# A change to a kernel

A Trainium2 kernel in Tile. Each change is traced through the code before it is run; then its result is given, and at the end why.

## The inputs

From the reference program:

~~~python
D_MODEL = 1024
BATCH = 1
SEQ = 1024
DEPTH = 1
SB_HEADS = 8
SB_HEAD_DIM = 128
SB_WIDTH = SB_HEADS * SB_HEAD_DIM
SB_BLOCK = 128
GDN_HEADS = 8
GDN_HEAD_DIM = 128
GDN_WIDTH = GDN_HEADS * GDN_HEAD_DIM
GDN_CONV = 4
GDN_CHUNK = 64
PEER_HEADS = 8
PEER_N_KEYS = 128
PEER_N_EXPERTS = PEER_N_KEYS * PEER_N_KEYS
PEER_D_KEY = 256
PEER_HALF = PEER_D_KEY // 2
PEER_TOPK = 16
PEER_TOKEN_BLOCK = 128
IN_WIDTH = 3 * SB_WIDTH + 3 * GDN_WIDTH + GDN_WIDTH + 2 * GDN_HEADS + 2 * D_MODEL
EPS = 1e-6
kernel_name = "hybrid_stickbreak_gdn_peer_block"
_drawn_inputs = setup_inputs
def setup_inputs(seed: int = 0) -> dict:
    key = jax.random.key(seed)
    ks = jax.random.split(key, 20)
    f32 = jnp.float32
    nrm = lambda k, shape, scale: jax.random.normal(k, shape, f32) * scale
    gain = lambda k, shape: 1.0 + 0.02 * jax.random.normal(k, shape, f32)
    dt = jnp.exp(jax.random.uniform(ks[7], (DEPTH, GDN_HEADS), f32, np.log(1e-3), np.log(1e-1)))
    return {
        "x": jax.random.normal(ks[0], (BATCH, SEQ, D_MODEL), f32),
        "mix_norm_w": gain(ks[1], (DEPTH, D_MODEL)),
        "w_in": nrm(ks[2], (DEPTH, D_MODEL, IN_WIDTH), D_MODEL ** -0.5),
        "sb_q_norm_w": gain(ks[3], (DEPTH, SB_HEAD_DIM)),
        "sb_k_norm_w": gain(ks[4], (DEPTH, SB_HEAD_DIM)),
        "gdn_conv_w": nrm(ks[5], (DEPTH, GDN_CONV, 3 * GDN_WIDTH), GDN_CONV ** -0.5),
        "gdn_a_log": jnp.log(jax.random.uniform(ks[6], (DEPTH, GDN_HEADS), f32, 1.0, 16.0)),
        "gdn_dt_bias": dt + jnp.log(-jnp.expm1(-dt)),
        "gdn_out_norm_w": gain(ks[8], (DEPTH, GDN_HEAD_DIM)),
        "w_branch_sb": nrm(ks[9], (DEPTH, SB_WIDTH, D_MODEL), SB_WIDTH ** -0.5),
        "w_branch_gdn": nrm(ks[10], (DEPTH, GDN_WIDTH, D_MODEL), GDN_WIDTH ** -0.5),
        "w_out": nrm(ks[11], (DEPTH, D_MODEL, D_MODEL), D_MODEL ** -0.5),
        "ffn_norm_w": gain(ks[12], (DEPTH, D_MODEL)),
        "peer_w_q": nrm(ks[13], (DEPTH, D_MODEL, PEER_HEADS * PEER_D_KEY), D_MODEL ** -0.5),
        "peer_keys1": nrm(ks[14], (DEPTH, PEER_HEADS, PEER_N_KEYS, PEER_HALF), PEER_HALF ** -0.5),
        "peer_keys2": nrm(ks[15], (DEPTH, PEER_HEADS, PEER_N_KEYS, PEER_HALF), PEER_HALF ** -0.5),
        "peer_u": nrm(ks[16], (DEPTH, PEER_N_EXPERTS, D_MODEL), D_MODEL ** -0.5),
        "peer_v": nrm(ks[17], (DEPTH, PEER_N_EXPERTS, D_MODEL), PEER_TOPK ** -0.5),
    }
def setup_inputs(seed=0):
    import zlib
    import numpy as np
    out = dict(_drawn_inputs(seed))
    spreads = {}
    factors = {'mix_norm_w': 2.896,
     'sb_q_norm_w': 7.777,
     'sb_k_norm_w': 7.49,
     'gdn_out_norm_w': 4.96,
     'ffn_norm_w': 24.874}
    for name, (base, spread) in spreads.items():
        noise = np.random.default_rng([zlib.crc32(name.encode()), seed]).standard_normal(out[name].shape)
        drawn = base * np.exp(spread * noise) if base else spread * noise
        out[name] = __import__('jax').numpy.asarray(drawn.astype(out[name].dtype))
    for name, factor in factors.items():
        out[name] = (out[name] * factor).astype(out[name].dtype)
    return out
~~~

## The kernel

This version passes the check below. Parts that the changes do not touch are left out, as marked.

~~~python
from contextlib import ExitStack, contextmanager
import numpy as np
import concourse.bass as bass
import concourse.tile as tile
from concourse import mybir
F32 = mybir.dt.float32
F32R = mybir.dt.float32r
BF16 = mybir.dt.bfloat16
I32 = mybir.dt.int32
U32 = mybir.dt.uint32
AF = mybir.ActivationFunctionType
OP = mybir.AluOpType
AX = mybir.AxisListType
PSUM = bass.MemoryType.PSUM
DRAM = bass.MemoryType.DRAM
P = 128
D = 1024
S = 1024
H = 8
TH = 512
NTB = TH // P
GT = 32
KD = D // P
CB = 256
EPS = 1e-6
PACE = dict(sb=1.1, gdn=1.8, logits=2.5, merge=4.0, out=1.5, route=1.0, table=0, dense=5.0)
NEG = -1e30
C_Q, C_K, C_V = 0, 1024, 2048
C_GQ, C_GK, C_GV, C_GZ = 3072, 4096, 5120, 6144
C_BA = 7168
C_GS, C_GG = 7184, 8208
class Block:
    def __init__(self, tc, ins, out):
        self.tc, self.nc, self.i, self.out, self.tok, self.turn = tc, tc.nc, ins, out, 0, 0
        self.rows, self.due = None, 0.0
    @contextmanager
    def later(self, n):
        self.tc.cur_priority += n
        yield
        self.tc.cur_priority -= n
    def acts(self, ins):
        self.tc.stamp_issue_order_token(ins.ins, f"acttab{self.tok}")
    def back_to_exp(self):
        self.acts(self.nc.scalar.preload_act_table_set("natural_log_exp_and_others"))
        self.tok += 1
    def split(self, hi, lo, src, scale=None):
        nc = self.nc
        if scale is None:
            nc.scalar.copy(hi, src)
            nc.vector.tensor_tensor(lo, src, hi.bitcast(F32), op=OP.subtract)
        else:
            nc.scalar.activation(hi, src, AF.Copy, scale=scale)
            nc.vector.scalar_tensor_tensor(lo, src, scale, hi.bitcast(F32), op0=OP.mult, op1=OP.subtract)
    def mm3(self, out, l, r, first, last):
        mm = self.nc.tensor.matmul
        mm(out, l[0], r[0], start=first, stop=False)
        mm(out, l[0], r[1], start=False, stop=False)
        mm(out, l[1], r[0], start=False, stop=last)
    def rsqrt(self, out, x, pool, n):
        nc = self.nc
        a = pool.tile([P, n], F32, name="rs_a")
        nc.scalar.activation(a, x, AF.Ln)
        nc.scalar.activation(a, a, AF.Exp, scale=-0.5)
        b = pool.tile([P, n], F32, name="rs_b")
        nc.vector.tensor_tensor(b, a, a, op=OP.mult)
        nc.vector.tensor_tensor(b, b, x, op=OP.mult)
        nc.vector.tensor_scalar(b, b, -0.5, 1.5, op0=OP.mult, op1=OP.add)
        nc.vector.tensor_tensor(out, a, b, op=OP.mult)
    def load_w(self, src, c0, n=CB):
        hi = self.wp.tile([P, KD, n], F32R, name="w_hi")
        lo = self.wp.tile([P, KD, n], F32R, name="w_lo")
        for k0 in range(0, KD, 4):
            raw = self.wraw.tile([P, 4, n], F32, name="w_raw")
            self.nc.sync.dma_start(raw, src[k0 * P:(k0 + 4) * P, c0:c0 + n].rearrange("(k p) n -> p k n", p=P))
            for k in range(k0, k0 + 4, 2):
                self.split(hi[:, k:k + 2], lo[:, k:k + 2], raw[:, k - k0:k - k0 + 2])
        return hi, lo
    def pzt(self, shape):
        self.turn ^= 1
        return self.pz.tile(shape, F32, name=f"pz{self.turn}")
    def proj_T(self, out, w, x, j):
        for k in range(KD):
            self.mm3(out, [a[:, k, j * P:(j + 1) * P] for a in w], [a[:, k] for a in x], k == 0, k == KD - 1)
    def proj_N(self, out, w, x, tb):
        for k in range(KD):
            self.mm3(out, [a[:, k, tb * P:(tb + 1) * P] for a in x], [a[:, k] for a in w], k == 0, k == KD - 1)
    def consts(self, cp, cg, cm, tp):
        nc, i = self.nc, self.i
        jp = tp.tile([P, P], I32, name="jp")
        nc.gpsimd.iota(jp, pattern=[[1, P]], base=0, channel_multiplier=-1)
        self.ident = cp.tile([P, P], F32, name="ident")
        nc.vector.tensor_scalar(self.ident, jp, 0.0, None, op0=OP.is_equal)
        self.identr = cm.tile([P, P], F32R, name="identr")
        nc.vector.tensor_scalar(self.identr, jp, 0.0, None, op0=OP.is_equal)
        self.strict = cm.tile([P, P], BF16, name="strict")
        nc.vector.tensor_scalar(self.strict, jp, 0.0, None, op0=OP.is_gt)
        self.tri_incl = cm.tile([P, P], F32, name="tri_incl")
        nc.vector.tensor_scalar(self.tri_incl, jp, 0.0, None, op0=OP.is_ge)
        self.neg_excl = cm.tile([P, P], BF16, name="neg_excl")
        nc.vector.tensor_scalar(self.neg_excl, jp, 0.0, NEG, op0=OP.is_lt, op1=OP.mult)
        self.negr_strict = cm.tile([P, P], F32R, name="negr_strict")
        nc.vector.tensor_scalar(self.negr_strict, jp, 0.0, NEG, op0=OP.is_le, op1=OP.mult)
        self.ntri = cm.tile([P, P], F32R, name="ntri")
        nc.vector.tensor_scalar(self.ntri, jp, 0.0, -1.0, op0=OP.is_le, op1=OP.mult)
        self.nones = cm.tile([P, P], F32R, name="nones")
        nc.vector.tensor_scalar(self.nones, jp, 1000.0, -1.0, op0=OP.is_le, op1=OP.mult)
        self.ones = cm.tile([P, P], F32, name="ones")
        nc.vector.memset(self.ones, 1.0)
        pp = tp.tile([P, P], I32, name="pp")
        nc.gpsimd.iota(pp, pattern=[[0, P]], base=0, channel_multiplier=1)
        jj = tp.tile([P, P], I32, name="jj")
        nc.gpsimd.iota(jj, pattern=[[1, P]], base=0, channel_multiplier=0)
        pq = tp.tile([P, 1], I32, name="pq")
        nc.vector.tensor_copy(pq, pp[:, 0:1])
        jj0 = tp.tile([P, P], I32, name="jj0")
# ... lines 116 to 118 left out
        for l in range(7):
            m = cm.tile([P, P], BF16, name=f"lev{l}")
            nc.vector.tensor_single_scalar(jj, pp, l, op=OP.logical_shift_right)
            nc.vector.tensor_scalar(m, jj, 1.0, -1.0, op0=OP.is_equal, op1=OP.mult)
            nc.vector.tensor_tensor(m, m, self.strict, op=OP.mult)
            self.lev.append(m)
        def col(name, src, n):
            t = cm.tile([P, n], F32, name=name)
            nc.sync.dma_start(t, src)
            return t
        self.qw = col("qw", i["sb_q_norm_w"].rearrange("o p -> p o"), 1)
        nc.vector.tensor_scalar(self.qw, self.qw, float(P) ** -0.5, None, op0=OP.mult)
        self.kw = col("kw", i["sb_k_norm_w"].rearrange("o p -> p o"), 1)
        self.gow = col("gow", i["gdn_out_norm_w"].rearrange("o p -> p o"), 1)
        self.convw = cm.tile([P, 4, 24], F32, name="convw")
        for t in range(4):
            nc.sync.dma_start(self.convw[:, t], i["gdn_conv_w"][0, t].rearrange("(k p) -> p k", p=P))
        self.dtb = cm.tile([P, H], F32, name="dtb")
        nc.sync.dma_start(self.dtb, i["gdn_dt_bias"].to_broadcast([P, H]))
        self.nega = cm.tile([P, H], F32, name="nega")
        nc.sync.dma_start(self.nega, i["gdn_a_log"].to_broadcast([P, H]))
        nc.scalar.activation(self.nega, self.nega, AF.Exp)
        nc.vector.tensor_scalar(self.nega, self.nega, -1.0, None, op0=OP.mult)
        it = tp.tile([P, 16], I32, name="it16")
        nc.gpsimd.iota(it, pattern=[[1, 16]], base=0, channel_multiplier=0)
        self.iota16 = cp.tile([P, 16], F32, name="iota16")
        nc.vector.tensor_copy(self.iota16, it)
        rows = tp.tile([P, 4], F32, name="rows")
        pf = tp.tile([P, 1], F32, name="pf")
# ... lines 148 to 151 left out
        pm = tp.tile([P, 1], I32, name="pm")
        nc.vector.tensor_single_scalar(pm, pq, 31, op=OP.bitwise_and)
        nc.vector.tensor_copy(pf, pm)
        it3 = tp.tile([P, GT], I32, name="it32")
        nc.gpsimd.iota(it3, pattern=[[1, GT]], base=0, channel_multiplier=0)
        self.sel = cg.tile([P, GT], F32, name="sel")
        nc.vector.tensor_copy(self.sel, it3)
        nc.vector.tensor_scalar(self.sel, self.sel, pf, None, op0=OP.is_equal)
        jc = tp.tile([P, P], F32, name="jc")
        nc.vector.tensor_scalar(jc, jj0, -64.0, None, op0=OP.add)
        self.selv = cg.tile([P, P], F32, name="selv")
# ... lines 163 to 166 left out
        it2 = tp.tile([P, P], I32, name="it128")
        nc.gpsimd.iota(it2, pattern=[[1, P]], base=0, channel_multiplier=0)
        self.iota128 = cp.tile([P, P], F32, name="iota128")
        nc.vector.tensor_copy(self.iota128, it2)
        self.ef = {b: [cg.tile([P, P], F32, name=f"ef{b}_{t}") for t in range(2)] for b in self.dense_blks}
        self.gate = [(cg if b in self.ef else cp).tile([P, P], F32, name=f"gate{b}") for b in range(S // P)]
        self.expert = {b: cp.tile([P, P], I32, name=f"expert{b}") for b in range(S // P) if b not in self.ef}
        self.state = cm.tile([P, H, P], F32, name="state")
        nc.vector.memset(self.state, 0.0)
        self.halo = cm.tile([P, 24, 3], F32, name="halo")
        nc.vector.memset(self.halo, 0.0)
    def norm_in(self, half, hx, pool):
        nc = self.nc
        wrow = pool.tile([P, D], F32, name="mixw")
        nc.sync.dma_start(wrow, self.i["mix_norm_w"].to_broadcast([P, D]))
        for tb in range(NTB):
            t0 = half * TH + tb * P
            x = pool.tile([P, D], F32, name="xin", bufs=2)
            nc.sync.dma_start(x, self.i["x"][0, t0:t0 + P, :])
            self.norm_T(hx, x, wrow, tb, pool)
    def sb_qk(self, hx, pair, col):
        nc, pool = self.nc, self.pj
        w = self.load_w(self.i["w_in"][0], col + pair * CB)
        ss = pool.tile([P, NTB, 2], F32, name="qk_ss")
        junk = pool.tile([P, P], F32, name="qk_junk", bufs=1)
        nat = pool.tile([P, 2, NTB, P], F32, name="pj")
        for tb in range(NTB):
            if tb % 2 == 0:
                ps2 = self.pmm.tile([P, 2, 2, P], F32, name="mm")
# ... lines 196 to 203 left out
        r = pool.tile([P, NTB, 2], F32, name="qk_r")
        self.rsqrt(r.rearrange("p a b -> p (a b)"), ssf, pool, NTB * 2)
        for tb in range(NTB):
            for h in range(2):
                nc.scalar.activation(nat[:, h, tb], nat[:, h, tb], AF.Copy, scale=r[:, tb, h:h + 1])
        return nat
    def sb_qk_T(self, nat, wcol, o):
        nc = self.nc
        for h in range(2):
            ps = self.pmm.tile([P, NTB, P], F32, name="mm")
            for tb in range(NTB):
                nc.tensor.transpose(ps[:, tb], nat[:, h, tb], self.ident)
            nc.scalar.activation(o[:, h], ps.rearrange("p a b -> p (a b)"), AF.Copy, scale=wcol)
    def sb_v(self, hx, pair, v):
        w = self.load_w(self.i["w_in"][0], C_V + pair * CB)
        for tb in range(NTB):
            if tb % 2 == 0:
                ps2 = self.pmm.tile([P, 2, CB], F32, name="mm")
            self.proj_N(ps2[:, tb % 2], w, hx, tb)
            if tb % 2 == 1:
                self.nc.scalar.copy(v[:, tb - 1:tb + 1], ps2)
    def sb_attend(self, half, head, q, kts, vs):
        nc, pool, mm = self.nc, self.ch, self.nc.tensor.matmul
        nb = len(kts)
        po = self.pc.tile([P, TH], F32, name="pc")
        pc = self.pc.tile([P, TH], F32, name="pc")
        for j in reversed(range(nb)):
# ... lines 231 to 235 left out
            pz = self.pzt([P, TH])
            mm(pz[:, c0:], kts[j], q[:, c0:], start=True, stop=True)
            t = pool.tile([P, TH], F32, name="sb_t", bufs=3)
            nc.scalar.activation(t[:, c0:], pz[:, c0:], AF.Abs)
            nc.scalar.activation(t[:, c0:], t[:, c0:], AF.Exp, scale=-1.0)
            nc.scalar.activation(t[:, c0:], t[:, c0:], AF.Ln, bias=1.0)
            nc.vector.scalar_tensor_tensor(t[:, c0:], pz[:, c0:], 0.0, t[:, c0:], op0=OP.max, op1=OP.add)
            if diag:
                nc.vector.tensor_tensor(t[:, c0:d1], t[:, c0:d1], self.strict, op=OP.mult)
            hi = pool.tile([P, TH], F32R, name="sb_hi", bufs=3)
            lo = pool.tile([P, TH], F32R, name="sb_lo", bufs=3)
# ... lines 247 to 251 left out
            a = pool.tile([P, TH], F32, name="sb_a", bufs=3)
# ... lines 253 to 263 left out
        o = pool.tile([P, TH], F32, name="sb_a", bufs=3)
        nc.scalar.copy(o, po)
        nc.sync.dma_start(self.o_sb[half][head], o)
    def sb_proj(self, half, hx, pair):
        nc = self.nc
        B = self.qkv.tile([P, 8, TH], F32, name="qkv")
# ... lines 270 to 280 left out
    def sb_pair(self, half, pair, kqv):
        nc = self.nc
        k, q, v = kqv
        for h in range(2):
            kts = [k[:, h, j * P:(j + 1) * P] for j in range(NTB)]
            vs = [v[:, j, h * P:(h + 1) * P] for j in range(NTB)]
            if half:
                ko = self.ch.tile([P, TH], F32, name="ko", bufs=2)
                nc.sync.dma_start(ko, self.k_old[pair][:, h])
                vo = self.ch.tile([P, NTB, P], F32, name="vo", bufs=2)
# ... lines 291 to 294 left out
    def mixers(self, half, hx):
        tp = lambda name, bufs: self.tc.tile_pool(name=name, bufs=bufs, reuse_waits="tile")
        with self.tc.tile_pool(name="pj", bufs=2, side="right", reuse_waits="tile") as self.pj, tp("qkv", 2) as self.qkv, \
                tp("gg", 1) as gg:
            nxt = self.sb_proj(half, hx, 0)
            with tp("sc", 2) as self.ch:
                for pair in range(H // 2):
                    cur = nxt
                    with self.later(2000):
                        if pair < H // 2 - 1:
                            nxt = self.sb_proj(half, hx, pair + 1)
                        else:
                            G = self.gdn_gates(half, hx, gg)
                            nxt = self.gdn_proj(half, hx, 0)
                    self.sb_pair(half, pair, cur)
            with tp("gc", 2) as self.ch:
                for pair in range(H // 2):
                    cur = nxt
# ... lines 313 to 319 left out
    def gdn_gates(self, half, hx, pool):
# ... lines 321 to 323 left out
        ps = self.pmm.tile([P, TH], F32, name="mm")[0:16]
        for k in range(KD):
            self.mm3(ps, [a[:, k] for a in w], [a[:, k] for a in hx], k == 0, k == KD - 1)
        bT = self.pj.tile([P, 2 * TH], F32, name="pj")[0:16, 0:TH]
        nc.scalar.copy(bT, ps)
        ps = self.pmm.tile([P, NTB, 16], F32, name="mm")
        for tb in range(NTB):
            nc.tensor.transpose(ps[:, tb], bT[:, tb * P:(tb + 1) * P], self.ident[0:16, 0:16])
        t = lambda nm: pool.tile([P, NTB, H], F32, name=nm)
        f = lambda a: a.rearrange("p a b -> p (a b)")
        a, e, beta, g = t("g_a"), t("g_e"), t("g_beta"), t("g_g")
        nc.scalar.activation(beta, ps[:, :, 0:H], AF.Exp, scale=-1.0)
        nc.vector.tensor_scalar(beta, beta, 1.0, None, op0=OP.add)
        nc.vector.reciprocal(beta, beta)
        nc.vector.tensor_tensor(a, ps[:, :, H:16], self.dtb[:, None, :].to_broadcast([P, NTB, H]), op=OP.add)
        nc.scalar.activation(e, a, AF.Abs)
        nc.scalar.activation(e, e, AF.Exp, scale=-1.0)
        nc.scalar.activation(e, e, AF.Ln, bias=1.0)
        nc.vector.scalar_tensor_tensor(a, a, 0.0, e, op0=OP.max, op1=OP.add)
        nc.vector.tensor_tensor(g, a, self.nega[:, None, :].to_broadcast([P, NTB, H]), op=OP.mult)
        ps2 = self.pmm.tile([P, 2, n], F32, name="mm")
        nc.tensor.matmul(ps2[:, 0], self.tri_incl, f(g), start=True, stop=True)
        nc.tensor.matmul(ps2[:, 1], self.ones, f(g), start=True, stop=True)
        G = {"beta": beta}
        G["gc"], G["ngc"], G["wk"], G["eg"], G["egl"] = t("gc"), t("ngc"), t("wk"), t("eg"), t("egl")
        nc.vector.tensor_copy(f(G["gc"]), ps2[:, 0])
        nc.vector.tensor_scalar(f(G["ngc"]), ps2[:, 0], -1.0, None, op0=OP.mult)
        nc.vector.tensor_tensor(f(G["wk"]), ps2[:, 1], f(G["gc"]), op=OP.subtract)
        nc.scalar.activation(f(G["wk"]), f(G["wk"]), AF.Exp)
        nc.scalar.activation(f(G["eg"]), f(G["gc"]), AF.Exp)
        nc.scalar.activation(f(G["egl"]), ps2[:, 1], AF.Exp)
        G["neg_eg"] = t("neg_eg")
        nc.vector.tensor_scalar(f(G["neg_eg"]), f(G["eg"]), -1.0, None, op0=OP.mult)
        return G
    def gdn_proj(self, half, hx, pair):
        nc, pool = self.nc, self.pj
        B = self.qkv.tile([P, 8, TH], F32, name="qkv")
        for n, col in enumerate((C_GQ, C_GK, C_GV, C_GZ)):
            w = self.load_w(self.i["w_in"][0], col + pair * CB)
            for h in range(2):
                ps = self.pmm.tile([P, TH], F32, name="mm")
# ... lines 365 to 368 left out
                else:
                    blk = n * H + pair * 2 + h
                    x = pool.tile([P, 2 * TH], F32, name="pj")[:, 0:3 + TH]
# ... lines 372 to 374 left out
                    cw = lambda t: self.convw[:, t, blk:blk + 1]
                    nc.scalar.activation(y, ps, AF.Copy, scale=cw(3))
                    for t in range(3):
                        nc.vector.scalar_tensor_tensor(y, x[:, t:t + TH], cw(t), y, op0=OP.mult, op1=OP.add)
# ... lines 379 to 381 left out
    def gdn_head(self, half, head, G, r):
        nc, pool, mm = self.nc, self.ch, self.nc.tensor.matmul
        qT, kT, vT, sz = r["q"], r["k"], r["v"], r["z"]
        f = lambda a: a.rearrange("p a b -> p (a b)")
        tb_sl = lambda a, c: a[:, c * P:(c + 1) * P]
        col = lambda nm, c: G[nm][:, c, head:head + 1]
        W = lambda nm, **kw: pool.tile([P, NTB, P], F32, name=nm, **kw)
        pg = lambda: self.pz.tile([P, NTB, P], F32, name=f"pz{head % 2}")
        pn = pg()
        pn2 = f(pn)[:, 0:8]
        for a, src in enumerate((qT, kT)):
            sq = W("g_TN").rearrange("p a b -> p (a b)")
            nc.scalar.activation(sq, src, AF.Square)
            for c in range(NTB):
                mm(pn2[:, a * 4 + c:a * 4 + c + 1], tb_sl(sq, c), self.ones[:, 0:1], start=True, stop=True)
        T = lambda nm: pool.tile([P, NTB], F32, name=nm)
        nrm = pool.tile([P, 8], F32, name="g_nrm")
        nc.vector.tensor_scalar(nrm, pn2, EPS, None, op0=OP.add)
        tq, tk = nrm[:, 0:4], nrm[:, 4:8]
        rk, rho, r2, br2, brr = T("g_rk"), T("g_rho"), T("g_r2"), T("g_br2"), None
        self.rsqrt(rk, tk, pool, NTB)
        nc.vector.tensor_tensor(rho, rk, tk, op=OP.mult)
        nc.vector.reciprocal(r2, tk)
        nc.vector.tensor_tensor(br2, r2, G["beta"][:, :, head], op=OP.mult)
        px = pg()
        for c in range(NTB):
            mm(px[:, c], col("gc", c).to_broadcast([P, P]), self.ident, start=True, stop=True)
        dec = W("g_dec")
        nc.vector.tensor_tensor(dec, px, self.neg_excl[:, None, :].to_broadcast([P, NTB, P]), op=OP.add)
        for c in range(NTB):
            nc.scalar.activation(dec[:, c], dec[:, c], AF.Exp, bias=col("ngc", c))
        pk = pg()
        for c in range(NTB):
            mm(pk[:, c], tb_sl(kT, c), tb_sl(kT, c), start=True, stop=True)
        MT = W("g_MT")
        for c in range(NTB):
            nc.vector.scalar_tensor_tensor(MT[:, c], pk[:, c], br2[:, c:c + 1], dec[:, c], op0=OP.mult, op1=OP.mult)
        M = W("g_M")
        p3 = pg()
        for c in range(NTB):
            nc.tensor.transpose(p3[:, c], MT[:, c], self.ident)
        nc.scalar.copy(M, p3)
        lev = lambda l: self.lev[l][:, None, :].to_broadcast([P, NTB, P])
        X, TT = MT, W("g_TT")
        nc.vector.tensor_tensor(X, MT, lev(0), op=OP.mult)
        nc.vector.tensor_tensor(TT, X, self.ident[:, None, :].to_broadcast([P, NTB, P]), op=OP.add)
        TN = W("g_TN")
        X = X[:, 0:2].rearrange("p c d -> p (c d)").rearrange("p (c d) -> p c d", c=NTB)
        for l in range(1, 7):
# ... lines 431 to 434 left out
            for c in range(NTB):
                nc.tensor.transpose(p4[:, c], TT[:, c], self.ident)
            nc.scalar.copy(TN, p4)
            p5 = pg()[:, 0:2].rearrange("p c d -> p (c d)").rearrange("p (c d) -> p c d", c=NTB)
            for c in range(NTB):
                mm(p5[:, c], M[:, c], odd(TT[:, c]), start=True, stop=True)
            n = lev.shape[1]
            r4 = lambda a: a.rearrange("p c (b s) -> p c b s", s=1 << l)
            nc.vector.tensor_tensor(r4(X), r4(p5), lev[:, None].to_broadcast([P, NTB, n, 1 << l]), op=OP.mult)
            p6 = pg()[:, 0:2].rearrange("p c d -> p (c d)").rearrange("p (c d) -> p c d", c=NTB)
            for c in range(NTB):
                mm(p6[:, c], TN[:, c], X[:, c], start=True, stop=True)
            to = odd(f(TT))
            nc.vector.tensor_tensor(to, cmp(p6), to, op=OP.add)
            self.gather("gdn")
        pq = pg()
        for c in range(NTB):
            mm(pq[:, c], tb_sl(kT, c), tb_sl(qT, c), start=True, stop=True)
        at = W("g_at", bufs=1)
        nc.vector.tensor_tensor(at, pq, dec, op=OP.mult)
        kn, vn = W("g_kn", bufs=1), W("g_vn", bufs=1)
        p1 = pg()
        for c in range(NTB):
            nc.tensor.transpose(p1[:, c], tb_sl(kT, c), self.ident)
        for c in range(NTB):
            nc.scalar.activation(kn[:, c], p1[:, c], AF.Copy, scale=col("wk", c))
        p2 = pg()
        for c in range(NTB):
            nc.tensor.transpose(p2[:, c], tb_sl(vT, c), self.ident)
        for c in range(NTB):
            nc.scalar.activation(vn[:, c], p2[:, c], AF.Copy, scale=rho[:, c:c + 1])
        St = self.state[:, head]
        o = dec
        for c in range(NTB):
            ps = self.pc.tile([P, 2, P], F32, name="pc")
            mm(ps[:, 0], tb_sl(kT, c), St, start=True, stop=True)
            mm(ps[:, 1], tb_sl(qT, c), St, start=True, stop=True)
            R = pool.tile([P, P], F32, name="g_R")
            nc.vector.scalar_tensor_tensor(R, ps[:, 0], col("neg_eg", c), vn[:, c], op0=OP.mult, op1=OP.add)
            o1 = pool.tile([P, P], F32, name="g_o1")
            nc.scalar.activation(o1, ps[:, 1], AF.Copy, scale=col("eg", c))
            ps = self.pc.tile([P, P], F32, name="pc")
            mm(ps, TT[:, c], R, start=True, stop=True)
            u = pool.tile([P, P], F32, name="g_u")
            nc.scalar.activation(u, ps, AF.Copy, scale=br2[:, c:c + 1])
            ps = self.pc.tile([P, 2, P], F32, name="pc")
            mm(ps[:, 0], kn[:, c], u, start=True, stop=True)
            mm(ps[:, 1], at[:, c], u, start=True, stop=True)
            nc.vector.scalar_tensor_tensor(St, St, col("egl", c), ps[:, 0], op0=OP.mult, op1=OP.add)
            nc.vector.tensor_tensor(o[:, c], ps[:, 1], o1, op=OP.add)
            self.gather("gdn")
        m = T("g_m")
        jk = pool.tile([P, P], F32, name="g_o1")
        for c in range(NTB):
            nc.scalar.activation(jk, o[:, c], AF.Square, accum_out=m[:, c:c + 1])
        t2, fr = T("g_t2"), T("g_fr")
        nc.vector.tensor_scalar(t2, tq, EPS * P, None, op0=OP.mult)
        nc.vector.scalar_tensor_tensor(t2, m, 1.0 / P, t2, op0=OP.mult, op1=OP.add)
        self.rsqrt(fr, t2, pool, NTB)
        nc.vector.tensor_tensor(o, o, fr[:, :, None].to_broadcast([P, NTB, P]), op=OP.mult)
        p7 = pg()
        for c in range(NTB):
            nc.tensor.transpose(p7[:, c], o[:, c], self.ident)
        ot = sz
        nc.vector.scalar_tensor_tensor(ot, f(p7), self.gow, sz, op0=OP.mult, op1=OP.mult)
        nc.sync.dma_start(self.o_gdn[half][head], ot)
    def gate_logits(self, half, hx):
        nc = self.nc
        for br, gcol in enumerate((C_GS, C_GG)):
            for c in range(D // CB):
                w = self.load_w(self.i["w_in"][0], gcol + c * CB)
                for j in range(2):
                    ps = self.pmm.tile([P, TH], F32, name="mm")
                    self.proj_T(ps, w, hx, j)
                    y = self.pj.tile([P, 2 * TH], F32, name="pj")[:, 0:TH]
                    nc.scalar.copy(y, ps)
                    nc.sync.dma_start(self.gl_d[half][br][c * 2 + j], y)
                    self.gather("logits")
    def merge(self, half, mg, pool):
        nc = self.nc
        part = pool.tile([P, KD, TH], F32, name="part")
        for br, (osrc, wname) in enumerate(((self.o_sb, "w_branch_sb"), (self.o_gdn, "w_branch_gdn"))):
            o = [pool.tile([P, KD, TH], F32R, name=f"o{a}") for a in range(2)]
            for h in range(H):
                raw = pool.tile([P, TH], F32, name="o_raw", bufs=3)
                nc.sync.dma_start(raw, osrc[half][h])
                self.split(o[0][:, h], o[1][:, h], raw)
            for c in range(D // CB):
                wb = self.load_w(self.i[wname][0], c * CB)
                for j in range(2):
                    k = c * 2 + j
                    th = pool.tile([P, TH], F32, name="th", bufs=4)
                    nc.sync.dma_start(th, self.gl_d[half][br][k])
                    self.acts(nc.scalar.activation(th, th, AF.Sigmoid))
                    pb = self.pmm.tile([P, TH], F32, name="mm")
# ... lines 530 to 532 left out
                    else:
                        nc.vector.tensor_tensor(th, pb, th, op=OP.mult)
                        nc.vector.tensor_tensor(th, th, part[:, k], op=OP.add)
                        self.split(mg[0][:, k], mg[1][:, k], th)
                    self.gather("merge")
            self.back_to_exp()
    def out_proj(self, half, mg, x2):
# ... lines 540 to 543 left out
        for c in range(D // CB):
            w = self.load_w(self.i["w_out"][0], c * CB)
            for tb in range(NTB):
                if tb % 2 == 0:
                    ps2 = self.pmm.tile([P, 2, CB], F32, name="mm")
# ... lines 549 to 552 left out
    def keys_T(self, kp):
        nc = self.nc
        kt = kp.tile([P, H, 2, P], F32, name="kt")
        for t, nm in enumerate(("peer_keys1", "peer_keys2")):
            raw = kp.tile([P, H, P], F32, name="kraw", bufs=2)
            nc.sync.dma_start(raw, self.i[nm][0].rearrange("h n d -> n h d"))
            for h0 in range(0, H, 4):
                ps = self.pzt([P, 4, P])
                for h in range(4):
                    nc.tensor.transpose(ps[:, h], raw[:, h0 + h], self.ident)
                nc.scalar.copy(kt[:, h0:h0 + 4, t], ps)
        nc.sync.dma_start(self.keys_d, kt)
    def ffn_norm(self, half, x2, hx, pool):
        nc = self.nc
        wrow = pool.tile([P, D], F32, name="ffnw")
        nc.sync.dma_start(wrow, self.i["ffn_norm_w"].to_broadcast([P, D]))
        for tb in range(NTB):
            h2 = self.norm_T(hx, x2[:, tb], wrow, tb, pool)
            nc.sync.dma_start(self.h2_d[half * NTB + tb], h2)
            nc.sync.dma_start(self.x2_d[half * NTB + tb], x2[:, tb])
            if half * NTB + tb in self.hd_d:
                for a in range(2):
                    nc.sync.dma_start(self.hd_d[tb][a], hx[a][:, :, tb * P:(tb + 1) * P].bitcast(F32))
    def norm_T(self, hx, x, wrow, tb, pool):
        nc = self.nc
        h = pool.tile([P, D], F32, name="n_h", bufs=2)
        ss = pool.tile([P, 1], F32, name="n_ss", bufs=2)
        nc.scalar.activation(h, x, AF.Square, accum_out=ss)
        nc.vector.tensor_scalar(ss, ss, 1.0 / D, EPS, op0=OP.mult, op1=OP.add)
        r = pool.tile([P, 1], F32, name="n_r", bufs=2)
        self.rsqrt(r, ss, pool, 1)
        nc.vector.scalar_tensor_tensor(h, x, r, wrow, op0=OP.mult, op1=OP.mult)
        for k0 in range(0, KD, 4):
            ps = self.pzt([P, 4, P])
            for k in range(4):
                nc.tensor.transpose(ps[:, k], h[:, (k0 + k) * P:(k0 + k + 1) * P], self.ident)
            self.split(*[a[:, k0:k0 + 4, tb * P:(tb + 1) * P] for a in hx], ps)
        return h
    def top16(self, v, ix, s):
        nc = self.nc
        nc.vector.max(v[:, 0:8], s)
        nc.vector.max_index(ix[:, 0:8], v[:, 0:8], s)
        nc.vector.match_replace(s, v[:, 0:8], s, -3.0e38)
        nc.vector.max(v[:, 8:16], s)
        nc.vector.max_index(ix[:, 8:16], v[:, 8:16], s)
    def route(self, half, hx, pool):
        nc, mm = self.nc, self.nc.tensor.matmul
        K = 16
        v = [self.rb.tile([P, 2, H, K], F32, name="r_v", bufs=4) for _ in range(NTB)]
        ix = [self.rb.tile([P, 2, H, K], U32, name="r_ix", bufs=4) for _ in range(NTB)]
        for h in range(H):
            w = self.load_w(self.i["peer_w_q"][0], h * CB)
            q = []
            for t in range(2):
                ps = self.pmm.tile([P, TH], F32, name="mm")
                self.proj_T(ps, w, hx, t)
                qt = pool.tile([P, TH], F32, name="r_q", bufs=3)
                nc.scalar.copy(qt, ps)
                q.append(qt)
            for tb in range(0, NTB, 2):
                ps = self.pzt([P, 2, 2, P])
                for u in range(2):
                    for t in range(2):
                        mm(ps[:, u, t], q[t][:, (tb + u) * P:(tb + u + 1) * P], self.keysT[:, h, t],
                           start=True, stop=True)
                s = pool.tile([P, 2, 2, P], F32, name="r_s", bufs=2)
                nc.scalar.copy(s, ps)
# ... lines 620 to 624 left out
    def route_block(self, half, tb, v, ix):
        nc = self.nc
        K = 16
# ... lines 628 to 630 left out
        cand = pool.tile([P, H, P], F32, name="r_scr")[:, :, 0:112]
        nc.vector.tensor_tensor(cand[:, :, 0:64].rearrange("p h (i j) -> p h i j", j=16),
                                v[:, 0, :, 0:4, None].to_broadcast([P, H, 4, 16]),
                                v[:, 1, :, None, :].to_broadcast([P, H, 4, 16]), op=OP.add)
        nc.vector.tensor_tensor(cand[:, :, 64:112].rearrange("p h (i j) -> p h i j", j=4),
                                v[:, 0, :, 4:16, None].to_broadcast([P, H, 12, 4]),
                                v[:, 1, :, None, 0:4].to_broadcast([P, H, 12, 4]), op=OP.add)
        cv = pool.tile(B3, F32, name="r_cv")
        c = pool.tile(B3, U32, name="r_c")
# ... lines 640 to 644 left out
        gs = pool.tile([P, H], F32, name="r_gs")
# ... lines 646 to 648 left out
        T = lambda nm, dt=F32: pool.tile(B3, dt, name=nm)
# ... lines 650 to 657 left out
        tab = pool.tile([P, 2, H, K], F32, name="r_tab")
        nc.vector.scalar_tensor_tensor(tab.rearrange("p t h k -> p (t h) k"), ix.rearrange("p t h k -> p (t h) k"),
                                       1.0 / 256, self.iota16[:, None, :].to_broadcast([P, 2 * H, K]),
                                       op0=OP.mult, op1=OP.add)
        HH = H // 2
        B4 = [P, HH, K, K]
        e = []
        for t in range(2):
            et = T(f"r_f{'ab'[t]}")
            for h0 in (0, HH):
                hs = slice(h0, h0 + HH)
                oh = pool.tile([P, D], F32, name="r_scr").rearrange("p (h k j) -> p h k j", h=HH, k=K)
                nc.vector.tensor_tensor(oh, tab[:, t, hs, None, :].to_broadcast(B4),
                                        fi[t][:, hs, :, None].to_broadcast(B4), op=OP.subtract)
                nc.vector.tensor_reduce(et[:, hs], oh, axis=AX.X, op=OP.min, apply_absolute_value=True)
            e.append(et)
        if blk in self.ef:
            for t in range(2):
# ... lines 676 to 680 left out
    def gate_consts(self, pool):
        nc = self.nc
        self.R = pool.tile([P, GT, P], F32R, name="gt_R")
        nc.vector.tensor_tensor(self.R, self.sel[:, :, None].to_broadcast([P, GT, P]),
                                self.selv[:, None, :].to_broadcast([P, GT, P]), op=OP.mult)
        self.L = [pool.tile([P, P], F32R, name=f"gt_L{a}") for a in range(2)]
        for L in self.L:
            nc.vector.tensor_scalar(L, self.iota128, 0.0, 1.0, op0=OP.mult, op1=OP.add)
    def gate_table(self, n, blk, pool):
        nc, mm = self.nc, self.nc.tensor.matmul
        ps = self.pzt([P, 2, P])
        for a, src in enumerate((self.ef[blk][0], self.gate[blk])):
            nc.tensor.transpose(ps[:, a], src, self.ident)
        tr = pool.tile([P, 3, P], F32, name="gt_tr", bufs=2)
        nc.scalar.copy(tr[:, 0:2], ps)
        nc.vector.tensor_scalar(tr[:, 2], tr[:, 1], -1.0, None, op0=OP.mult)
        er = pool.tile([P, 2, P], F32R, name="gt_er", bufs=2)
        nc.vector.tensor_scalar(er[:, 0], self.ef[blk][1], -64.0, None, op0=OP.add)
        nc.vector.tensor_tensor(er[:, 1], er[:, 0].bitcast(F32), er[:, 0].bitcast(F32), op=OP.mult)
        R = 8
        for c in range(P // GT):
            L = self.L[c % 2]
            for a in range(2):
                nc.sync.dma_start(L[a * GT:(a + 1) * GT].bitcast(F32), er[c * GT:(c + 1) * GT, a].bitcast(F32))
            stg = pool.tile([P, P, GT], F32, name="gt_stg", bufs=2)
            for t0 in range(0, GT, R):
                t1 = c * GT + t0
                B = [P, R, P]
                o1 = pool.tile(B, F32, name="gt_o1", bufs=3)
                nc.vector.tensor_tensor(o1, self.iota128[:, None, :].to_broadcast(B),
                                        tr[:, 0, t1:t1 + R, None].to_broadcast(B), op=OP.is_equal)
                o2 = pool.tile(B, F32, name="gt_o2", bufs=3)
                gated = t1 // R % 2 == 0
                for u0 in range(0, R, 4):
                    pd = self.pz.tile([P, 4, P], F32, name="pz1")
                    mm(pd, L[0:3 * GT], self.R[0:3 * GT, t0 + u0:t0 + u0 + 4], start=True, stop=True)
                    if gated:
                        for u in range(4):
                            t = t1 + u0 + u
                            nc.scalar.activation(o2[:, u0 + u], pd[:, u], AF.Relu, scale=tr[:, 2, t:t + 1],
                                                 bias=tr[:, 1, t:t + 1])
                    else:
                        nc.scalar.activation(o2[:, u0:u0 + 4], pd, AF.Relu, scale=-1.0, bias=1.0)
                if not gated:
                    nc.vector.tensor_tensor(o1, o1, tr[:, 1, t1:t1 + R, None].to_broadcast(B), op=OP.mult)
                for u0 in range(0, R, 4):
                    pg = self.pc.tile([P, 4, P], F32, name="pc")
                    for u in range(u0, u0 + 4):
                        mm(pg[:, u - u0], o2[:, u], o1[:, u], start=True, stop=True)
                    nc.scalar.copy(stg[:, :, t0 + u0:t0 + u0 + 4], pg.rearrange("p t e -> p e t"))
                self.gather("table")
            nc.sync.dma_start(self.g_d[(n * P + c * GT) // GT], stg)
    def dense(self, hx, blks, G, routes, gctx):
        nc, mm = self.nc, self.nc.tensor.matmul
        nb = len(blks)
        W = nb * P
        x0 = TH - W
        NE1 = P
        GQ = 4
        LEAD, SL, PRE, NA, AB, VB, GB = 6, 0, 8, 8, 10, 6, 1
        U, V = self.i["peer_u"][0], self.i["peer_v"][0]
        with ExitStack() as ctx:
            pool = lambda *a, **k: ctx.enter_context(self.tc.tile_pool(*a, reuse_waits="tile", **k))
            up = pool(name="up", bufs=2)
            def prep(e1):
                raw = up.tile([P, D], F32, name="u_raw")
                nc.sync.dma_start(raw, U[e1 * P:(e1 + 1) * P, :])
                ut = [up.tile([P, KD, P], F32R, name=f"ut{a}") for a in range(2)]
                for k0 in range(0, KD, 4):
                    ps = self.pz.tile([P, 4, P], F32, name="pz0")
                    for k in range(4):
                        nc.tensor.transpose(ps[:, k], raw[:, (k0 + k) * P:(k0 + k + 1) * P], self.ident)
                    self.split(ut[0][:, k0:k0 + 4], ut[1][:, k0:k0 + 4], ps)
                return ut
            uts, acts, A, gts, Vs = [prep(0)], [], [], [], []
            def scores():
                e1 = len(acts)
                if e1 + 1 < NE1:
                    uts.append(prep(e1 + 1))
                ut = uts[e1]
                ps = self.pmm.tile([P, W], F32, name="mm")
                for k in range(KD):
                    for a in range(2):
                        mm(ps, ut[0][:, k], hx[a][:, k, x0:], start=k + a == 0, stop=False)
                for k in range(KD):
                    mm(ps, ut[1][:, k], hx[0][:, k, x0:], start=False, stop=k == KD - 1)
                act = up.tile([P, W], F32, name="u_act", bufs=NA)
                nc.scalar.activation(act, ps, AF.Gelu)
                acts.append(act)
            def weigh(vp):
                e1 = len(A)
                act = acts[e1]
                if e1 % GQ == 0:
                    gts.append(vp.tile([P, W // GT, GQ, GT], F32, name="d_g", bufs=GB))
# ... lines 775 to 779 left out
                nc.vector.tensor_tensor(a3, a3, gts[-1][:, :, e1 % GQ], op=OP.mult)
                a2 = [vp.tile([P, W], F32R, name=f"d_a{a}", bufs=AB) for a in range(2)]
                self.split(a2[0], a2[1], act)
                A.append(a2)
            def values(vp):
                k = len(Vs)
                e1, dh = k // (2 * G) * G + k % G, k // G % 2
                raw = up.tile([P, 2, 512], F32, name="v_raw")
                nc.sync.dma_start(raw, V[e1 * P:(e1 + 2) * P, dh * 512:dh * 512 + 512].rearrange("(q p) d -> p q d", p=P))
                v2 = [vp.tile([P, 2, 512], F32R, name=f"d_v{a}", bufs=VB // 2) for a in range(2)]
                self.split(v2[0], v2[1], raw)
                Vs.extend([[a[:, q] for a in v2] for q in range(2)])
            for n, blk in enumerate(b for b in blks if b < NTB):
                for a in range(2):
                    nc.sync.dma_start(hx[a][:, :, x0 + n * P:x0 + (n + 1) * P].bitcast(F32), self.hd_d[blk][a])
            with self.tc.tile_pool(name="gt", bufs=1, reuse_waits="tile") as gt:
                self.gate_consts(gt)
                for n, blk in enumerate(blks):
                    if blk >= NTB:
                        routes[blk - NTB]()
                    self.gate_table(n, blk, gt)
# ... lines 801 to 806 left out
            gctx.close()
            vp = pool(name="vp", bufs=2)
            acc = vp.tile([P, nb, D], F32, name="d_acc", bufs=1)
            gp2 = pool(name="gp2", bufs=1)
            self.row_bufs += [(gp2, f"gb_row{4 + k}") for k in range(2)]
            for k in range(0, VB, 2):
                values(vp)
            for k in range(LEAD):
                weigh(vp)
            for k in range(2 * NE1):
                g, dh, q = k // (2 * G), k // G % 2, k % G
                if q == 0:
                    ps = [self.pc.tile([P, 512], F32, name="pc") if n % 2 else self.pz.tile([P, 512], F32, name="pz1")
                          for n in range(nb)]
                for n in range(nb):
                    self.mm3(ps[n], [a[:, n * P:(n + 1) * P] for a in A[g * G + q]], Vs[k], q == 0, q == G - 1)
                    if q == G - 1:
                        sl = slice(dh * 512, dh * 512 + 512)
# ... lines 825 to 828 left out
                if k % 2 == 1:
                    if len(acts) < min(NE1, k // 2 + 1 + LEAD + SL):
                        scores()
                    if len(A) < NE1:
                        weigh(vp)
                    self.gather("dense")
                    if len(Vs) < 2 * NE1:
                        values(vp)
            del self.row_bufs[4:]
            for n, blk in enumerate(blks):
                nc.sync.dma_start(self.out[0, blk * P:(blk + 1) * P, :], acc[:, n])
    def gather_rows(self, blks):
# ... lines 841 to 844 left out
        for blk in blks:
            h2 = self.gp.tile([P, D], F32, name="gb_h2", bufs=1)
            nc.sync.dma_start(h2, self.h2_d[blk])
            act = self.gp.tile([P, n], F32, name="gb_act")
            ix = self.expert[blk]
            acc = None
            for p in range(2 * n):
                if p == n:
# ... lines 853 to 855 left out
                    acc = self.gp.tile([P, D], F32, name="gb_h2", bufs=1)
# ... lines 857 to 859 left out
                r = pool.tile([P, D], F32, name=name, bufs=1)
# ... lines 861 to 867 left out
                if self.anchor is not None:
                    self.tc.add_manual_dep(i.ins, self.anchor.name, mybir.DependencyInfo(
# ... lines 870 to 888 left out
    def half(self, half, hx, new_h, st, x2_in):
        nc, tc = self.nc, self.tc
        tp = lambda name, **k: tc.tile_pool(name=name, bufs=1, reuse_waits="tile", **k)
# ... lines 892 to 897 left out
        with tp("rt") as rt:
            with tp("fn") as fn:
                x2 = fn.tile([P, NTB, D], F32, name="x2")
                self.keysT = rt.tile([P, H, 2, P], F32, name="keysT")
# ... lines 902 to 906 left out
                hf = [hb.tile([P, KD, TH], F32R, name=f"hf{a}") for a in range(2)]
# ... lines 908 to 915 left out
def block_kernel(tc, ins, out, x2_in=None, dense_blks=(2, 3, 6, 7), G=8):
# ... lines 917 to 919 left out
    with ExitStack() as ctx:
        pool = lambda *a, **k: ctx.enter_context(tc.tile_pool(*a, **k))
        b.acts(nc.scalar.preload_act_table_set("natural_log_exp_and_others"))
        dr = pool(name="dram", bufs=1, space=DRAM)
        b.o_sb = [[dr.tile([P, TH], F32, name=f"osb{a}_{h}") for h in range(H)] for a in range(2)]
        b.o_gdn = [[dr.tile([P, TH], F32, name=f"ogd{a}_{h}") for h in range(H)] for a in range(2)]
        b.k_old = [dr.tile([P, 2, TH], F32, name=f"kold{h}") for h in range(H // 2)]
        b.v_old = [dr.tile([P, NTB, CB], F32, name=f"vold{h}") for h in range(H // 2)]
        b.gl_d = [[[dr.tile([P, TH], F32, name=f"gl{a}{c}_{h}") for h in range(KD)] for c in range(2)] for a in range(2)]
        b.hd_d = {n: [dr.tile([P, KD, P], F32, name=f"hd{n}_{a}") for a in range(2)] for n in b.dense_blks if n < NTB}
        b.g_d = dr.tile([len(b.dense_blks) * P // GT, P, P, GT], F32, name="g_d")
        b.h2_d = [dr.tile([P, D], F32, name=f"h2d{a}") for a in range(S // P)]
        b.x2_d = [dr.tile([P, D], F32, name=f"x2d{a}") for a in range(S // P)]
        b.keys_d = dr.tile([P, H, 2, P], F32, name="keys_d")
# ... lines 934 to 939 left out
        cg = gctx.enter_context(tc.tile_pool(name="cg", bufs=1, side="right"))
        b.rb = gctx.enter_context(tc.tile_pool(name="rb", bufs=1, side="right"))
        with ExitStack() as rctx:
            right = lambda name, bufs: rctx.enter_context(tc.tile_pool(name=name, bufs=bufs, side="right"))
# ... lines 944 to 947 left out
            new_h = lambda: [hp.tile([P, KD, TH], F32R, name=f"h{a}") for a in range(2)]
            with tc.tile_pool(name="ctmp", bufs=1) as tp:
# ... lines 950 to 965 left out
_INS = ("x", "mix_norm_w", "w_in", "sb_q_norm_w", "sb_k_norm_w", "gdn_conv_w", "gdn_a_log", "gdn_dt_bias",
        "gdn_out_norm_w", "w_branch_sb", "w_branch_gdn", "w_out", "ffn_norm_w", "peer_w_q", "peer_keys1",
        "peer_keys2", "peer_u", "peer_v")
def kernel(**inputs):
# ... lines 970 to 973 left out
    for name in _INS:
        a = np.ascontiguousarray(inputs[name])
        arrays[name] = a
        ins[name] = nc.dram_tensor(name, a.shape, mybir.dt.from_np(a.dtype), kind="ExternalInput").ap()
    out = nc.dram_tensor("out", (1, S, D), F32, kind="ExternalOutput").ap()
# ... lines 979 to 982 left out
~~~

## The check

Each version is built for the chip and then run in the instruction-level simulator with its race detector on. The run must end, and the outputs must be finite and agree with the reference within bounds. A version can fail by a data race, a semaphore race, a deadlock, NaN or inf, wrong values, a read of memory that it has not written, or a refusal by the build. The simulator fills memory that was never written with NaN and refuses most reads of bytes that still belong to an earlier tile. Tile gives a tile its slot at its first write; tiles of one tag take their slots in the order in which the code first writes them, while other ready work may be reordered; a deadlock over slots is found when the kernel is built.

## Change 1, to the kernel above

~~~diff
--- before.py
+++ after.py
@@ -96,8 +96,9 @@
         nc.vector.tensor_scalar(self.strict, jp, 0.0, None, op0=OP.is_gt)
         self.tri_incl = cm.tile([P, P], F32, name="tri_incl")
         nc.vector.tensor_scalar(self.tri_incl, jp, 0.0, None, op0=OP.is_ge)
-        self.neg_excl = cm.tile([P, P], BF16, name="neg_excl")
-        nc.vector.tensor_scalar(self.neg_excl, jp, 0.0, NEG, op0=OP.is_lt, op1=OP.mult)
+        self.negr_excl = cm.tile([P, NTB, P], F32R, name="negr_excl")
+        for c in range(NTB):
+            nc.vector.tensor_scalar(self.negr_excl[:, c], jp, 0.0, NEG, op0=OP.is_lt, op1=OP.mult)
         self.negr_strict = cm.tile([P, P], F32R, name="negr_strict")
         nc.vector.tensor_scalar(self.negr_strict, jp, 0.0, NEG, op0=OP.is_le, op1=OP.mult)
         self.ntri = cm.tile([P, P], F32R, name="ntri")
@@ -406,10 +407,10 @@
         px = pg()
         for c in range(NTB):
             mm(px[:, c], col("gc", c).to_broadcast([P, P]), self.ident, start=True, stop=True)
+        mm(f(px), self.identr, f(self.negr_excl), start=False, stop=True, skip_group_check=True)
         dec = W("g_dec")
-        nc.vector.tensor_tensor(dec, px, self.neg_excl[:, None, :].to_broadcast([P, NTB, P]), op=OP.add)
-        for c in range(NTB):
-            nc.scalar.activation(dec[:, c], dec[:, c], AF.Exp, bias=col("ngc", c))
+        for c in range(NTB):
+            nc.scalar.activation(dec[:, c], px[:, c], AF.Exp, bias=col("ngc", c))
         pk = pg()
         for c in range(NTB):
             mm(pk[:, c], tb_sl(kT, c), tb_sl(kT, c), start=True, stop=True)
@@ -491,7 +492,8 @@
         nc.vector.tensor_scalar(t2, tq, EPS * P, None, op0=OP.mult)
         nc.vector.scalar_tensor_tensor(t2, m, 1.0 / P, t2, op0=OP.mult, op1=OP.add)
         self.rsqrt(fr, t2, pool, NTB)
-        nc.vector.tensor_tensor(o, o, fr[:, :, None].to_broadcast([P, NTB, P]), op=OP.mult)
+        for c in range(NTB):
+            nc.scalar.activation(o[:, c], o[:, c], AF.Copy, scale=fr[:, c:c + 1])
         p7 = pg()
         for c in range(NTB):
             nc.tensor.transpose(p7[:, c], o[:, c], self.ident)
@@ -786,9 +788,10 @@
                 e1, dh = k // (2 * G) * G + k % G, k // G % 2
                 raw = up.tile([P, 2, 512], F32, name="v_raw")
                 nc.sync.dma_start(raw, V[e1 * P:(e1 + 2) * P, dh * 512:dh * 512 + 512].rearrange("(q p) d -> p q d", p=P))
-                v2 = [vp.tile([P, 2, 512], F32R, name=f"d_v{a}", bufs=VB // 2) for a in range(2)]
-                self.split(v2[0], v2[1], raw)
-                Vs.extend([[a[:, q] for a in v2] for q in range(2)])
+                for q in range(2):
+                    v2 = [vp.tile([P, 512], F32R, name=f"d_v{a}", bufs=VB) for a in range(2)]
+                    self.split(v2[0], v2[1], raw[:, q])
+                    Vs.append(v2)
             for n, blk in enumerate(b for b in blks if b < NTB):
                 for a in range(2):
                     nc.sync.dma_start(hx[a][:, :, x0 + n * P:x0 + (n + 1) * P].bitcast(F32), self.hd_d[blk][a])
~~~

### Trace

1. The hunks in order.
 - consts: `neg_excl` (BF16, [P, P], 256 bytes a partition) goes. `negr_excl` (F32R, [P, NTB, P], 2048 bytes a partition) comes into pool `cm`, filled by four VectorE writes.
 - gdn_head, decay: a fifth matmul goes into `px` (PSUM tag `pz0` or `pz1`, one bank) with `start=False`. The VectorE add is removed, and four ScalarE Exp read `px[:, c]` directly.
 - gdn_head, output norm: one VectorE multiply becomes four ScalarE copies with a per-partition scale.
 - dense, `values`: tags `d_v0` and `d_v1` change from three slots of [P, 2, 512] to six slots of [P, 512].

2. The new constant. With NTB = 4, `self.negr_excl[:, c]` for c = 0, 1, 2, 3 covers all 512 columns, so no byte is left unwritten. The value is (j - p < 0) * -1e30, the same predicate as the removed tile. F32R written by `tensor_scalar` is also the form of `negr_strict`. The growth is 1792 bytes a partition in `cm`; the total of the live pools cannot be formed from the printed lines. The old name `neg_excl` has only the printed use in `gdn_head`, which the diff replaces; the left-out lines of consts and gdn_head cannot be read.

3. Operands of the new matmul. `self.identr` is F32R [P, P], written in `consts` before use. `f(self.negr_excl)` is [128, 512], F32R, and `f(px)` is [128, 512] fp32, which is 2048 bytes, exactly one bank. Both inputs are F32R in SBUF. The product identity * mask gives 0 * -1e30 = 0 off the diagonal and the mask on it, all finite. The operands and the size are legal.

4. What does the fifth matmul add to? The writes into the bank, in TensorE program order, are:
 - c = 0: `mm(px[:, 0], ..., start=True, stop=True)`, columns 0 to 127.
 - c = 1: the same with columns 128 to 255.
 - c = 2: columns 256 to 383.
 - c = 3: columns 384 to 511.
 - then `mm(f(px), self.identr, f(self.negr_excl), start=False, ...)`, columns 0 to 511.
 The Trainium skill (PSUM) states that a matmul with `first_mm` clears the written-bits of the whole 2 KiB bank over the quadrants it writes, not only those of its own columns; data stays, and a later matmul without the flag adds where the bit is set and overwrites where it is clear.

5. The bits by hand. M is 128, so all four quadrants are touched each time.
 - After c = 0: bits set on 0 to 127.
 - After c = 1: the bank is cleared, then 128 to 255 are set; 0 to 127 are clear, though their data remain.
 - After c = 2: only 256 to 383 are set.
 - After c = 3: only 384 to 511 are set.
 - Fifth matmul: 384 to 511 receive gc + mask. Columns 0 to 383 are overwritten by the mask alone.
 The old code had no such trouble, since each column group was finished by one matmul and VectorE added the mask after reading. `skip_group_check=True` turns off a group check, and does not change the bits. So for c = 0, 1, 2 the term gc_j is lost.

6. What do the Exp instructions then give? In the intended case, `px[p, c, j]` is gc_j (lhsT is gc broadcast over its columns, rhs the identity), and the bias is `col("ngc", c)` = -gc_p. The result is exp(gc_j - gc_p) for j >= p, at most 1 because gc falls with the token. In this version blocks 0 to 2 hold exp(0 - gc_p) for j >= p and exp(-1e30 - gc_p) = 0 for j < p. Is that finite? It overflows fp32 once -gc_p exceeds about 88.7.

7. The size of gc. `g` is softplus(a + dt_bias) * (-A), with A uniform in 1 to 16, and `tri_incl` sums it over the 128 tokens of a block. The projection a has a spread of about 2.9, since `mix_norm_w` is multiplied by 2.896 and `w_in` has scale 1/32. The bias lies between about -6.9 and -2.3. At a bias of -4.6 the mean softplus is near 0.13, so the sum over 128 tokens is about 17; at -2.3 it is about 0.5 and 66. Times A near 8 this gives roughly 140 to 500. Some of the 8 heads therefore pass 88 well before p = 127, over blocks 0 to 2 of both halves. For those rows `dec` is inf.

8. The path of the inf. `MT[:, c] = pk * br2 * dec` gives signed inf, or NaN on a zero. Next `nc.vector.tensor_tensor(X, MT, lev(0), op=OP.mult)` multiplies it by a mask whose entries are mostly 0; inf * 0 is NaN. `TT = X + ident` keeps it, and the transposes and matmuls on `TT` and `M` spread it over the partitions. `u`, the state `St` and `o` become NaN, then `o_gdn`, and through `merge` the output. Heads with small A stay finite but wrong.

9. Ordering of the ScalarE reads of `px`. They follow the fifth matmul over the same tile, and Tile tracks that dependency per bank; `pk = pg()` takes another slot or waits for the readers. No race appears. `dec` is now first written by ScalarE over all four column blocks before VectorE reads `dec[:, c]` for `MT`. The order is covered.

10. The output norm. `fr[:, c:c + 1]` is a [P, 1] SBUF scale written by `rsqrt`, and each c multiplies `o[:, c]` in place with equal addresses. The old broadcast multiplied by the same value per row and block. The arithmetic agrees.

11. The `values` hunk. Space: 3 slots * 4096 bytes = 12288 before; 6 slots * 2048 = 12288 now, per tag. The prologue `range(0, VB, 2)` makes three calls, so Vs[0] to Vs[5] fill six slots. At k = 1 the matmuls on Vs[0] and Vs[1] are already issued, then `values` asks for two slots: those two. At k = 3 it is Vs[2] and Vs[3]. The last call comes when len(Vs) is 254, at k = 249; it reuses the slots of Vs[248] and Vs[249], both already consumed. `raw[:, q]` is [P, 512] and matches. No cyclic wait arises.

12. Weighing. The only fault found is the fifth matmul at step 5, present on every schedule because TensorE writes land in program order. It harms the values of three blocks in four, and by steps 7 and 8 overflows the exponential in some heads, so non-finite numbers should be met before any comparison of finite ones. The remaining doubts are the unformed space total and whether every drawn head stays below the overflow point, which the estimate makes unlikely. The forecast is inf or NaN, with plain wrong values as second choice.

Verdict before the run: it produces NaN or inf (chance of passing: 5 in 100).

### Result

The version produced NaN or inf.

~~~text
NonfiniteError: dt.float32@pz0_3658_set:[[512, 128], [1, 128]]_acted has 5460 nonfinite elements, 33.3251953125%
~~~

## Trying a fix

Step 5 found it. The message's `pz0` pattern is one [128, 128] `px[:, c]` fed to Exp. Its 5460 elements equal 104 * 105 / 2, the j >= p entries of rows 24 to 127: step 6's overflow. The mask must join each column group before the next `start=True`.

~~~diff
--- before.py
+++ after.py
@@ -407,6 +407,6 @@
         px = pg()
         for c in range(NTB):
-            mm(px[:, c], col("gc", c).to_broadcast([P, P]), self.ident, start=True, stop=True)
-        mm(f(px), self.identr, f(self.negr_excl), start=False, stop=True, skip_group_check=True)
+            mm(px[:, c], col("gc", c).to_broadcast([P, P]), self.ident, start=True, stop=False)
+            mm(px[:, c], self.identr, self.negr_excl[:, c], start=False, stop=True)
         dec = W("g_dec")
         for c in range(NTB):
~~~

Each group of 128 columns now opens, adds its mask while its bits are set, and closes before the next group clears the bank. Every Exp reads gc plus mask, so kept entries stay at or below about 1. The ordinary group check applies again. No tile or slot count changes. The remaining risk is a fault hidden later, in the output norm or `values`; steps 10 and 11 argue against one. Chance of passing: 91 in 100.

The patched version passed the check.

The run bears out that a column group whose mask is added before the next `start=True` keeps its gc; the patched version was not run on a chip. The "must" above holds only while every group has its own `start=True`: with that flag on the c = 0 matmul alone, the other three would overwrite where the bits are clear and set them, and one bank-wide mask matmul would then add to all four groups (not run). The patch cures the fault and also removes `skip_group_check=True`. It gives up one bank-wide mask matmul for four. The message names no instruction, so "fed to Exp" is an inference, well supported by the count. The output norm and `values` hunks passed with it, untested alone.

## Why change 1 failed

The skill page on PSUM decides the case: `start=True` clears the written-bits of the whole 2 KiB bank over the quadrants written, and a later `start=False` matmul adds only where a bit is set. Before the change no later matmul accumulated into `px`; VectorE added the mask after reading. By the same measured rule a chip would lose gc as well (not run).

The trace in hindsight. Steps 4 to 6 decided it, with the bits followed by hand through five matmuls. The spread estimate in step 7 was a guess at magnitude, and the count in the message bears it out for the reported block. The NaN path of step 8 was not reached, since the check stopped at an activation. The patched version keeps the other hunks, so the space total left open in step 2, the output norm of step 10 and the slots of step 11 passed together in the build and simulator.

To carry over. When several matmuls with `start=True` fill parts of one PSUM bank in the same partition quadrants and a later `start=False` matmul writes there, follow the written-bits through the whole bank in issue order, because only the columns written since the last clear will accumulate.
